# A change to a kernel

A Trainium2 kernel in raw Bass. Each change is traced through the code before it is run; then its result is given, and at the end why.

## The inputs

From the reference program:

~~~python
D_MODEL = 1024
BATCH = 1
SEQ = 512
DEPTH = 2
N_MIXERS = 4
D_FF = 2816
NORM_EPS = 1e-6
N_SUBLAYERS = 3
N_ADA = 3 * N_SUBLAYERS
POOL_WINDOWS = (2, 4, 8, 16)
POOL_GROUP = D_MODEL // len(POOL_WINDOWS)
POOL_MAX_W = max(POOL_WINDOWS)
FOX_HEADS = 16
FOX_HEAD_DIM = D_MODEL // FOX_HEADS
FOX_BLOCK = 128
S5_GROUP = 16
S5_GROUPS = D_MODEL // S5_GROUP
S5_STATE = 64
S5_DT_MIN = 1e-3
S5_DT_MAX = 1e-1
CONV_WIDTH = 3
LAYERS_PER_MIXER = tuple(len(range(m, DEPTH, N_MIXERS)) for m in range(N_MIXERS))
HEAD_DIM = 64
A_HEADS = 8
B_HEADS = 4
DILATED_CONFIGS = ((128, 1), (512, 4), (2048, 16))
MAX_WINDOW = 2048
Q_BLOCK = 128
A_WIDTH = A_HEADS * HEAD_DIM
B_QK_WIDTH = B_HEADS * 2 * HEAD_DIM
B_V_WIDTH = B_HEADS * 2 * HEAD_DIM
ATTN_IN = 3 * A_WIDTH + 2 * B_QK_WIDTH + B_V_WIDTH
ATTN_OUT = A_WIDTH + B_V_WIDTH
ATTN_SPLITS = (A_WIDTH, 2 * A_WIDTH, 3 * A_WIDTH, 3 * A_WIDTH + B_QK_WIDTH, 3 * A_WIDTH + 2 * B_QK_WIDTH)
LRU_WIDTH = D_MODEL
LRU_BLOCKS = 8
def setup_inputs(seed=0):
    out = dict(first_inputs(seed))
    for name, value in second_inputs(seed + 1).items():
        if name != "x":
            out[name + "_2"] = value
    return out
def setup_inputs(seed=0):
    import zlib
    import numpy as np
    out = dict(_drawn_inputs(seed))
    spreads = {}
    factors = {'norm_g': 3.893,
     'pool_scale': 3.228,
     'fox_q_gain': 8.0,
     'fox_k_gain': 8.0,
     'attn_norm_2': 3.626,
     'a_q_norm_2': 32.708,
     'a_k_norm_2': 40.372,
     'b_q_norm_2': 7.292,
     'b_k_norm_2': 7.352,
     'b_sub_norm_2': 157.857,
     'b_lam_q1_2': 32.448,
     'b_lam_k1_2': 200.0,
     'rec_norm_2': 20.439,
     'rec_conv_b_2': 13.783,
     'rec_gate_a_b_2': 58.646,
     'rec_gate_x_b_2': 57.278,
     'ffn_norm_2': 18.45,
     'ffn_conv_b_2': 31.924}
    for name, (base, spread) in spreads.items():
        noise = np.random.default_rng([zlib.crc32(name.encode()), seed]).standard_normal(out[name].shape)
        drawn = base * np.exp(spread * noise) if base else spread * noise
        out[name] = __import__('jax').numpy.asarray(drawn.astype(out[name].dtype))
    for name, factor in factors.items():
        out[name] = (out[name] * factor).astype(out[name].dtype)
    return out
~~~

## The kernel

This version passes the check below. Parts that the changes do not touch are left out, as marked.

~~~python
from contextlib import ExitStack, nullcontext
import numpy as np
import concourse.bass as bass
from concourse import mybir
F32, F32R, BF16, I32 = mybir.dt.float32, mybir.dt.float32r, mybir.dt.bfloat16, mybir.dt.int32
ALU = mybir.AluOpType
ACT = mybir.ActivationFunctionType
S, D, KT = 512, 1024, 8
DFF, FFN2 = 2816, 3072
NSUB = 6
ADA = 3 * D
EPS = 1e-6
RING = 4
HEADS, HD = 16, 64
MASKED = -1e30
RSQRT_SEED = float(0x5F3759DF)
SEG = [0, 128, 384, 768, 1280]
PAIRS = HEADS // 2
# ... lines 19 to 26 left out
COMBINED = 4
FINISHED = {True: (1, 2, 3, 4, 5, 6, 7, 8), False: (1, 2, 3, 5, 4, 6, 7, 8)}
SUM_SLOT = 3
# ... lines 30 to 63 left out
def make_plan(upto=None):
    seq = [("start", {})]
    for s in range(NSUB):
# ... lines 67 to 69 left out
        elif s == 4:
            seq += [("attproj", dict(fox=True)), ("attend", dict(fox=True)), ("project", dict(gate=s, src="attend"))]
        else:
            seq.append(("ffn", dict(gate=s, conv=None, halves=[(6, 12), (5, 10)])))
    seq += [("norm", dict(s=None, gain="attn_norm", gcol=0)), ("attproj", dict(fox=False)),
            ("attend", dict(fox=False)), ("project", dict(gate=None, src="attend")),
# ... lines 76 to 84 left out
    plan = []
    for i, (kind, f) in enumerate(seq):
        normed = i + 1 < len(seq) and seq[i + 1][0] == "norm"
        full = FULL_TILES[kind] if normed else 4
        st = dict(f, kind=kind, full=full, **at)
        plan.append(st)
        add = dict.fromkeys(at, 0)
        if kind == "norm":
            st["full"] = plan[-2]["full"]
# ... lines 94 to 113 left out
        elif kind == "attend":
# ... lines 115 to 123 left out
    for st, after in zip(plan, plan[1:] + [None]):
        st["next"] = after if after is not None and after["kind"] == "norm" else None
    return plan, at["c"]
def chunks_to(nt, t):
    return ((t + 1) * nt + 7) // 8
def build(nc, A, out, upto=None):
    plan, NCH = make_plan(upto)
    ctx = ExitStack()
    with ctx:
        def sb(name, shape, dt=F32, at=None):
            return (at or ctx).enter_context(nc.sbuf_tensor(name, shape, dt))
        def sem(name):
            return ctx.enter_context(nc.semaphore(name))
# ... lines 137 to 139 left out
        X = sb("X", [128, KT, S])
        HH = sb("HH", [128, KT, S], F32R)
        HL = sb("HL", [128, KT, S], F32R)
        with ExitStack() as hidden:
            AH = sb("AH", [128, 12, S], F32R, hidden)
            AL = sb("AL", [128, 12, S], F32R, hidden)
        arena = sb("arena", [128, 12 * 1024])
        with ExitStack() as squares:
            SH = sb("SH", [128, 4, S], F32R, squares)
            SL = sb("SL", [128, 4, S], F32R, squares)
        acc = sb("acc", [128, 2, ADA])
        piece = sb("piece", [128, 1536])
        with ExitStack() as temps:
            WK = sb("WK", [128, 4, S], F32, temps)
            SG = sb("SG", [128, 2, S], F32, temps)
            PR = sb("PR", [128, 2, S], F32, temps)
            HT = sb("HT", [128, 2, S], F32, temps)
# ... lines 157 to 161 left out
        ident = sb("ident", [128, 128])
# ... lines 163 to 165 left out
        ones = sb("ones", [128, 128])
        bones = sb("bones", [128, 128])
        bonesr = sb("bonesr", [128, 128], F32R)
        mod = sb("mod", [128, NSUB, 24])
        st4 = sb("st4", [128, 6, 4])
        sp4 = sb("sp4", [128, 8, KT])
        lam = sb("lam", [128, 8])
        gains = sb("gains", [128, 8])
        NM = sb("NM", [128, 4, 4])
# ... lines 175 to 180 stand in the diff
        KB = arena[:, 4096:8192].rearrange("p (k t) -> p k t", k=KT)
        VB = arena[:, 8192:12288].rearrange("p (k c) -> p k c", k=4)
        XIN = QB.rearrange("p k t -> p (k t)").rearrange("p (a c) -> p a c", a=4)
        ROOT0 = WK[:, 3, :]
        SH0 = HT[:, 1, :]
        ADA0 = arena[:, 4096:12288].rearrange("p (a c) -> p a c", a=8)
        condb = acc[:, 1, 0:1024]
        cond_row = PR[0:1, :, :].rearrange("p a c -> p (a c)")
        ada_tiles = [acc[:, 1, 1024:2048], acc[:, 1, 2048:3072], piece[:, 0:1024]]
        accf = acc[:, :, :].rearrange("p a c -> p (a c)")
        SP_ = accf[:, 0:5120].rearrange("p (s c) -> p s c", s=4)
        OT = accf[:, 5120:6144].rearrange("p (s q w) -> p s q w", s=2, q=4)
        OT_flat = lambda pair: OT[:, pair % 2, :, :].rearrange("p q w -> p (q w)")
# ... lines 194 to 214 left out
        def plain(fox, i):
            return fox or i >= COMBINED
        def tile_of(fox, i):
            return i if fox else SECOND[i]
        def before(pair, a, b):
            n = min(max(pair - PAIRS, 0), COMBINED)
            return a * (pair - n) + b * n
        def t_rounds(fox, i):
            return T_FIRST if fox else T_PLAIN if plain(fox, i) else T_COMBINED
# ... lines 224 to 229 stand in the diff
        bias_in = [sem(f"bias_in{i}") for i in range(4)]
        hi_done, lo_done, chunk_used, bank_free = (sem(n) for n in (
            "hi_done", "lo_done", "chunk_used", "bank_free"))
        ident_in, cond_in, mods_in, rest_in, bands_in = (sem(n) for n in (
            "ident_in", "cond_in", "mods_in", "rest_in", "bands_in"))
        x_in = [sem(f"x_in{i}") for i in range(2)]
        ones_done, identb_done, bonesr_done, first_squares, x_copied, root_kept = (sem(n) for n in (
            "ones_done", "identb_done", "bonesr_done", "first_squares", "x_copied", "root_kept"))
        x_copied_vec, x_copied_late = (sem(n) for n in ("x_copied_vec", "x_copied_late"))
        cond_wide, cond_done, ada0_step, ada_step = (sem(n) for n in (
            "cond_wide", "cond_done", "ada0_step", "ada_step"))
        xt_done, x_ready, sq_ready, sq_added, sq_used, mean_ready = (sem(n) for n in (
            "xt_done", "x_ready", "sq_ready", "sq_added", "sq_used", "mean_ready"))
        tile_done = sem("tile_done")
        seed_ready, root_ready, rb_ready = (sem(n) for n in (
            "seed_ready", "root_ready", "rb_ready"))
        ht_done, hh_done, h_ready, vec_step, act_step = (sem(n) for n in (
            "ht_done", "hh_done", "h_ready", "vec_step", "act_step"))
        gate_act, act_hi, a_ready, conv_base, tap_done, prod = (sem(n) for n in (
            "gate_act", "act_hi", "a_ready", "conv_base", "tap_done", "prod"))
        qk_square, qk_stat, qk_var, qk_root, qk_done, v_half = (sem(n) for n in (
            "qk_square", "qk_stat", "qk_var", "qk_root", "qk_done", "v_half"))
        qk_hi, qk_lo, f_read = (sem(n) for n in ("qk_hi", "qk_lo", "f_read"))
        f_neg, f_exp, f_log, cum_done, cum_out = (sem(n) for n in (
            "f_neg", "f_exp", "f_log", "cum_done", "cum_out"))
        score_done, s_ready, p_ready, tr_done, pt_act, pt_vec = (sem(n) for n in (
# ... lines 256 to 263 stand in the diff
        mixed, mixed_all, pooled = (sem(n) for n in ("mixed", "mixed_all", "pooled"))
        rc_base, rc_tap, rc_conv, rc_hi, rc_ready = (sem(n) for n in (
            "rc_base", "rc_tap", "rc_conv", "rc_hi", "rc_ready"))
        gate_used, gates_done, tanh_done, exp_done, t_read, root_done = (sem(n) for n in (
            "gate_used", "gates_done", "tanh_done", "exp_done", "t_read", "root_done"))
        ix_done, y_done, gelu_ready, y_prod, y_hi = (sem(n) for n in (
            "ix_done", "y_done", "gelu_ready", "y_prod", "y_hi"))
        out_rows, out_vec, out_act, out_done = (sem(n) for n in (
            "out_rows", "out_vec", "out_act", "out_done"))
# ... lines 273 to 291 left out
        def _(sp):
            x_rows = A["x"].rearrange("b (a p) c -> p (b a) c", p=128)
            nmod = COL["pscale"]
            sp.dma_start(ident[:, :], A["ident"]).then_inc(ident_in, 16)
            sp.dma_start(cond_row, A["params"][0:1, NCOL + NBAND:]).then_inc(cond_in, 16)
            for i in range(2):
                sp.dma_start(XIN[:, :, 512 * i:512 * i + 512], x_rows[:, :, 512 * i:512 * i + 512]).then_inc(x_in[i], 16)
            sp.dma_start(par[:, 0:nmod], A["params"][:, 0:nmod]).then_inc(mods_in, 16)
            def load(c, slot):
                sp.dma_start(raw[:, slot, :], A["stream"][c, :, :]).then_inc(raw_full[slot], 16)
            def load_ada0(k):
                for m in (2 * k, 2 * k + 1):
                    if m >= 8:
                        sp.wait_ge(ada0_step, m - 7)
                    j = k if m % 2 else 8 + k
                    sp.dma_start(ADA0[:, m % 8, :], A["stream"][NCH + j, :, :]).then_inc(ada0_in[m % 8], 16)
            load_ada0(0)
            load(0, 0)
            load(1, 1)
            load_ada0(1)
            load_ada0(2)
            load(2, 2)
            load_ada0(3)
            load(3, 3)
            for k in range(4, KT):
                load_ada0(k)
                sp.wait_ge(lo_done, k - 3)
                load(k, k - 4)
                if k == 4:
                    sp.dma_start(par[:, nmod:NCOL], A["params"][:, nmod:NCOL]).then_inc(rest_in, 16)
# ... lines 322 to 336 stand in the diff
            for a in range(4):
                sp.wait_ge(out_vec, a + 1)
                sp.dma_start(rows[:, a, 512:D], XOUT[:, a, 512:D]).then_inc(out_done, 16)
            sp.wait_ge(out_done, 80)
        @block.gpsimd
        def _(pl):
            steps = [0]
            def pool_link(ins):
                steps[0] += 1
# ... lines 346 to 349 left out
            for m, (s, j) in enumerate(ADA_ORDER):
                if m >= ADA_RING:
                    pl.wait_ge(ada_step, m + 1 - ADA_RING)
                pl.dma_start(ada_tiles[m % ADA_RING], A["stream"][NCH + s * NADA + j, :, :]).then_inc(ada_in[m % ADA_RING], 16)
            for st in plan:
                if st["kind"] == "attend":
                    if st["fox"]:
                        pl.wait_ge(rest_in, 48)
                        pl.wait_ge(cum_done, 1)
                        for qt in range(4):
                            pl.dma_start(negcum[:, SEG[qt]:SEG[qt + 1]], HT[0:HEADS, 0, 0:128 * (qt + 1)]).then_inc(cum_out, 16)
                        pl.wait_ge(cum_out, 64)
                    for i in range(PAIRS):
# ... lines 363 to 367 left out
                        for u in range(2):
                            h, slot = 2 * tile_of(st["fox"], i) + u, 2 * (pair % 2) + u
                            if st["fox"]:
                                pl.dma_start(TB[slot], negcum[h:h + 1, :].broadcast_to((128, SEG[4]))).then_inc(bias_in[slot], 16)
                            else:
                                table = h if h < 8 else 8 + (h - 8) // 2
                                pl.dma_start(TB[slot], A["alibi"][table, :, :]).then_inc(bias_in[slot], 16)
                        for u in range(2) if st["fox"] else ():
                            slot = 2 * (pair % 2) + u
                            pl.wait_ge(bias_in[slot], 16 * (i // 2 + 1))
                            for qt in range(4):
                                diagonal = TB[slot][:, SEG[qt + 1] - 128:SEG[qt + 1]]
                                ins = pl.tensor_tensor(diagonal, diagonal, maskf[:, :], ALU.add)
                            ins.then_inc(bias_masked, 1)
                        if not st["fox"] and i >= COMBINED:
                            k = i - COMBINED
                            v, y, t = pst[:, 0, :], RS[:, k % 2, :], pst[:, 1, :]
                            pl.wait_ge(sub_summed, 4 * k + 4)
# ... lines 386 to 410 left out
        def _(act):
            at = dict(split=0)
            F = nc.scalar.activation
            def split(c, dc=0):
# ... lines 415 to 418 left out
                F(wh[:, r, :], raw[:, r, :], ACT.Copy).then_inc(hi_done, 1)
            def split_until(n):
                while at["split"] < min(n, NCH):
# ... lines 422 to 427 left out
            F(identb[:, :], ident[:, :], ACT.Copy).then_inc(identb_done, 1)
# ... lines 429 to 432 left out
            def late_constants():
                act.wait_ge(rest_in, 48)
                F(bonesr[:, :], bones[:, :], ACT.Copy).then_inc(bonesr_done, 1)
# ... lines 436 to 439 left out
            def x_copy(k):
                act.wait_ge(xt_done, k + 1)
                F(X[:, k, :], PS[k // 4][:, k % 4, :], ACT.Copy).then_inc(x_copied if k < 4 else x_copied_late, 1)
# ... lines 443 to 445 left out
            def square(nm, k, h=None):
# ... lines 447 to 453 left out
                slot = (i - 1) % 3 if i >= 1 and k else SUM_SLOT
                F(WK[:, slot, cols(h)], X[:, k, cols(h)], ACT.Square).then_inc(sq_ready, 1)
# ... lines 456 to 459 left out
            def h_hi(nm, j):
# ... lines 461 to 468 left out
                else:
                    F(HH[:, k, cols(h)], src, ACT.Copy).then_inc(hh_done, 1)
# ... lines 471 to 499 left out
            def pair_exp(pair, i, rounds):
                n = 0
                for rnd, qts in enumerate(ROUNDS):
                    for u in range(2):
                        for qt in qts:
# ... lines 505 to 507 left out
                            slot = 2 * (pair % 2) + u
                            act.wait_ge(s_ready, 8 * pair + n)
                            if n == 1 and pair >= 2:
                                act.wait_ge(rz_ready, pair - 1)
                            seg = SP_[:, slot, SEG[qt]:SEG[qt + 1]]
                            F(seg, seg, ACT.Exp, bias=NM[:, slot, qt:qt + 1], scale=-1.0,
                              accum_out=Z[:, slot, qt:qt + 1]).then_inc(p_ready, 1)
            def hidden_group(st, e, g, c_end, cv, j, dt, it):
# ... lines 516 to 534 left out
                F(dst, PR[:, :, :], ACT.Copy).then_inc(act_hi, 1)
            for st in plan:
                kind, c, g = st["kind"], st["c"], st["g"]
                if kind == "norm":
                    m = st["m"]
                    if m == 0:
# ... lines 541 to 544 left out
                        F(ROOT0.rearrange("p (h t) -> p h t", h=2), root_bank(PS[0], None), ACT.Copy).then_inc(root_kept, 1)
# ... lines 546 to 567 left out
                elif kind == "ffn":
                    e, cv, j = st["e"], st["cv"], 0
                    c_last = c + sum(4 * ng + nt for ng, nt in st["halves"])
                    for ng, nt in st["halves"]:
                        pairs = ng // 2
                        if st is plan[2] and c == st["c"]:
# ... lines 574 to 582 left out
                        with act.Fori(0, pairs) if pairs else nullcontext(0) as it:
# ... lines 584 to 595 left out
                        if st is plan[2] and c < c_last - nt:
# ... lines 597 to 604 left out
                elif kind == "poolmix":
                    for part in range(2):
                        act.wait_ge(chunk_used, c + part + 1)
                        F(ZT[:, 0:2, 512 * part:512 * part + 512], PS[(g + part) % 2][:, 0:2, :], ACT.Copy).then_inc(mixed, 1)
# ... lines 609 to 615 left out
                elif kind == "attproj":
                    def square_hi(idx, t):
                        act.wait_ge(qk_square, idx + 1)
                        F(SH[:, t, :], WK[:, t, :], ACT.Copy).then_inc(qk_hi, 1)
                    for i in range(4):
# ... lines 621 to 633 left out
                        for t in range(4):
                            F(dst[:, t, :], PS[g % 2][:, t, :], ACT.Copy).then_inc(act_step, 1)
# ... lines 636 to 650 left out
                        c, g = c_end, g + 1
                    split_until(c + 4 + RING)
                    pair_exp(st["a"] // 2, 0, (0, 1))
                    split_until(c + 7 + RING)
                    pair_exp(st["a"] // 2, 0, (2,))
                    act.wait_ge(chunk_used, c + 8)
                    F(VB[:, 2:4, 512:1024], PS[(g + 1) % 2][:, 2:4, :], ACT.Copy).then_inc(v_half, 1)
                elif kind == "attend":
                    p0, fox = st["a"] // 2, st["fox"]
# ... lines 660 to 672 stand in the diff
                        if 1 <= i <= PAIRS:
                            b = p0 + i - 1
                            if b >= 1:
                                act.wait_ge(pv_done, b)
                            m = 0
                            for r, (bank, mine) in enumerate(t_rounds(fox, i - 1)):
                                n = min(4, 10 * (1 + plain(fox, i - 1)) - m)
                                if mine:
                                    act.wait_ge(tr_done, before(b, 5, 3) + r + 1)
                                    F(PTS[:, m:m + n, :], attend_bank(bank, g)[:, 0:128 * n], ACT.Copy).then_inc(pt_act, 1)
                                m += n
                        if 1 <= i < PAIRS:
                            pair_exp(p0 + i, i, (2,))
                        if 2 <= i <= PAIRS + 1:
                            b = p0 + i - 2
                            act.wait_ge(pv_read, b + 1)
                            if plain(fox, i - 2):
                                F(HH[:, tile_of(fox, i - 2), :], OT_flat(b), ACT.Copy).then_inc(o_hi, 1)
                            else:
                                if i >= 3:
                                    act.wait_ge(sub_summed, 4 * (i - 2))
                                if i >= 4:
                                    act.wait_ge(sub_root, i - 3)
                                for qt in range(4):
                                    F(SQ_JUNK[:, qt, :], OT[:, b % 2, qt, :], ACT.Square, accum_out=SZ[:, b % 2, qt:qt + 1])\
                                        .then_inc(sub_summed, 1)
                elif kind == "rec":
# ... lines 700 to 704 left out
                    def rec_hi(t):
                        act.wait_ge(rc_conv, t + 1)
                        F(AH[:, t, :], WK[:, t % 4, :], ACT.Copy).then_inc(rc_hi, 1)
# ... lines 708 to 726 left out
                    def bank_read(done, n, order):
                        act.wait_ge(done, n)
# ... lines 729 to 741 left out
                    def y_high(t):
                        act.wait_ge(y_prod, t + 1)
                        F(HH[:, t, :], gelu_at(t // 4)[:, t % 4, :], ACT.Copy).then_inc(y_hi, 1)
# ... lines 745 to 790 left out
                elif kind == "finish":
                    act.wait_ge(xt_done, KT + 2)
                    for a in range(4):
                        F(XOUT[:, a, 512:D], PS[g % 2][:, a, :], ACT.Copy).then_inc(out_act, 1)
# ... lines 795 to 805 left out
        def _(dve):
# ... lines 807 to 812 left out
            def split(c, dc=0):
                r = c % RING
                dve.wait_ge(hi_done, dc + (c + 1))
                TT(wl[:, r, :], raw[:, r, :], wh[:, r, :].bitcast(F32), ALU.subtract).then_inc(lo_done, 1)
# ... lines 817 to 820 left out
            def rsqrt(y, v, t, last=None):
                link(TS(y.bitcast(I32), v.bitcast(I32), -0.5, RSQRT_SEED, ALU.mult, ALU.add))
                for i in range(3):
# ... lines 824 to 826 left out
                    if i == 2 and last is not None:
                        ins.then_inc(last, 1)
# ... lines 829 to 1033 left out
            def pair_scores(pair, i, fox, g, rounds):
                if 0 in rounds and i >= 2:
                    dve.wait_ge(tr_done, before(pair - 1, 5, 3))
                for rnd, qts in enumerate(ROUNDS):
                    for u in range(2) if rnd in rounds else ():
                        slot = 2 * (pair % 2) + u
                        if rnd == 0 and fox:
                            dve.wait_ge(bias_masked, 2 * pair + u + 1)
                        elif rnd == 0:
                            dve.wait_ge(bias_in[slot], 16 * (4 + i // 2 + 1))
                        dve.wait_ge(score_done, 6 * pair + 2 * rnd + u + 1)
                        for qt in qts:
                            w, o = 128 * (qt + 1), (128 if qt == 2 else 0)
                            nc.vector.tensor_tensor_reduce(
                                SP_[:, slot, SEG[qt]:SEG[qt + 1]], attend_bank(u + 2 * (rnd == 1), g)[:, o:o + w],
                                TB[slot][:, SEG[qt]:SEG[qt + 1]], -1.0, 3e38,
                                ALU.add, ALU.min, NM[:, slot, qt:qt + 1]).then_inc(s_ready, 1)
            def pair_sums(pair, i, fox):
                slot = 2 * (pair % 2)
                dve.wait_ge(p_ready, 8 * pair + 8)
                if plain(fox, i):
                    nc.vector.reciprocal(rz[:, slot:slot + 2, :], Z[:, slot:slot + 2, :]).then_inc(rz_ready, 1)
                    return
                link(nc.vector.reciprocal(rz[:, slot:slot + 2, :], Z[:, slot:slot + 2, :]))
                link(TS(rz[:, slot + 1, :], rz[:, slot + 1, :], lam[:, 5:6], None, ALU.mult))
                TT(rz[:, slot + 1, :], rz[:, slot + 1, :], Z[:, slot, :], ALU.mult).then_inc(rz_ready, 1)
                dve.wait_ge(rz_ready, pair + 1)
                for qt in (3, 2, 1, 0):
                    first, second = (SP_[:, slot + u, SEG[qt]:SEG[qt + 1]] for u in range(2))
                    STT(first, second, rz[:, slot + 1, qt:qt + 1], first, ALU.mult, ALU.add).then_inc(combined, 1)
# ... lines 1064 to 1087 left out
            for st in plan:
# ... lines 1089 to 1147 left out
                elif kind == "ffn":
# ... lines 1149 to 1152 left out
                    for ng, nt in st["halves"]:
                        if ada:
                            paired = st is plan[2] and c == st["c"]
# ... lines 1156 to 1162 left out
                            for u in range(2 if paired else 0, ng):
                                for i in range(4):
                                    split_until(c + RING + 1 + i)
                                    n = (2 if i < 3 else 1) if st is plan[2] else 1 if i < 3 else 2
# ... lines 1167 to 1173 left out
                        with dve.Fori(0, pairs) if pairs else nullcontext(0) as it:
# ... lines 1175 to 1218 left out
                elif kind == "attproj":
                    for i in range(4):
                        c += 4
                        if st["fox"] and i == 0:
# ... lines 1223 to 1235 left out
                            nc.vector.tensor_tensor_scan(HT[0:HEADS, 0, :], ones[0:HEADS, 0:1].broadcast_to((HEADS, S)), p,
# ... lines 1237 to 1260 left out
                    split_until(c + 4 + RING)
                    pair_scores(st["a"] // 2, 0, st["fox"], g + 2, (0, 1))
                    split_until(c + 7 + RING)
                    pair_scores(st["a"] // 2, 0, st["fox"], g + 2, (2,))
                    dve.wait_ge(chunk_used, c + 8)
                    nc.vector.tensor_copy(VB[:, 0:2, 512:1024], PS[(g + 1) % 2][:, 0:2, :]).then_inc(v_half, 1)
                    dve.wait_ge(v_half, 2 if st["fox"] else 4)
                    dve.sem_inc(bank_free, 1)
# ... lines 1269 to 1288 stand in the diff
                                    dve.wait_ge(o_turned, i - 3)
                                TT(OT[:, b % 2, :, :], attend_bank(6, g).rearrange("p (q w) -> p q w", q=4),
                                   rz[:, 2 * (b % 2), :].unsqueeze(2).broadcast_to((128, 4, 128)), ALU.mult)\
                                    .then_inc(pv_read, 1)
                        if 1 <= i < PAIRS:
                            pair_scores(p0 + i, i, fox, g, (2,))
                        if 3 <= i and not plain(fox, i - 3):
                            b = p0 + i - 3
                            ot = OT[:, b % 2, :, :]
                            dve.wait_ge(sub_root, i - 3 + 1)
                            TT(ot, ot, RS[:, b % 2, :].unsqueeze(2).broadcast_to((128, 4, 128)), ALU.mult)\
                                .then_inc(sub_normed, 1)
                        if 4 <= i < 4 + COMBINED and not fox:
                            k = SECOND[i - 4]
                            dve.wait_ge(o_hi, p0 + FINISHED[fox][i - 4])
                            STT(HL[:, k, :], attend_bank(TURN_BANK, g), gains[:, 6:7], HH[:, k, :].bitcast(F32),
                                ALU.mult, ALU.subtract).then_inc(o_ready, 1)
                        if 1 <= i <= PAIRS:
                            b = p0 + i - 1
# ... lines 1308 to 1310 left out
                            for r, (bank, on_act) in enumerate(t_rounds(fox, i - 1)):
                                n = min(4, 10 * (1 + plain(fox, i - 1)) - m)
                                if not on_act:
                                    dve.wait_ge(tr_done, before(b, 5, 3) + r + 1)
                                    nc.vector.tensor_copy(PTS[:, m:m + n, :], attend_bank(bank, g)[:, 0:128 * n])\
                                        .then_inc(pt_vec, 1)
                                m += n
                        if 2 <= i <= PAIRS + 1 and plain(fox, i - 2):
                            k = tile_of(fox, i - 2)
                            dve.wait_ge(o_hi, p0 + FINISHED[fox][i - 2])
                            TT(HL[:, k, :], OT_flat(p0 + i - 2), HH[:, k, :].bitcast(F32), ALU.subtract)\
                                .then_inc(o_ready if i - 2 < KT - 1 else bank_free, 1)
                elif kind == "rec":
                    c0 = c
                    def y_lo(t):
                        dve.wait_ge(y_hi, t + 1)
                        TT(HL[:, t, :], gelu_at(t // 4)[:, t % 4, :], HH[:, t, :].bitcast(F32), ALU.subtract)\
                            .then_inc(o_ready, 1)
                    def rec_tap(t, tap):
# ... lines 1330 to 1334 left out
                        y = WK[:, t % 4, sh:S]
                        STT(y, PS[(g0 + t // 4) % 2][:, t % 4, 0:S - sh], par[:, col:col + 1], y, ALU.mult, ALU.add)\
# ... lines 1337 to 1414 left out
        def _(pe):
            MM = nc.tensor.matmul
            def unit(c, half, g, operands, first, last, dc=0, swap=False, lo_after=None, signal=None, after_halves=False):
                r = c % RING
                if half == 0:
                    pe.wait_ge(lo_done, dc + (c + 1))
# ... lines 1421 to 1429 left out
                else:
                    for j in range(4):
# ... lines 1432 to 1437 left out
                        for i, (l, x) in enumerate(trio):
                            mm = MM(PS[g % 2][:, j, :], l, x, start=(first and i == 0), stop=(last and i == 2),
                                    skip_group_check=after_halves)
# ... lines 1441 to 1462 left out
            def halved_units(c, g, nm, inserts, skip_after):
                ps, m = PS[g % 2], nm["m"]
                for h in range(2):
                    for k in range(m):
                        cc, at_ = c + k // 2 + (k > skip_after), nm["h"] + h * m + k + 1
                        if k % 2 == 0:
                            pe.wait_ge(lo_done, cc + 1)
                        hh, hl = HH[:, k, cols(h)], HL[:, k, cols(h)]
                        first = h == 0 and k == 0
# ... lines 1472 to 1497 left out
            def keep_busy(g, n):
                for _ in range(n):
                    MM(PS[g % 2][:, 1, :], identb[:, :], identb[:, :].unsqueeze(1).broadcast_to((128, 4, 128)),
                       start=True, stop=True, skip_group_check=True)
            def square_sums(nm, h):
                ps = PS[nm["g"] % 2]
                pe.wait_ge(sq_added, nm["sa"] + x_parts(nm).index((7, h)))
                for a in (2 * h, 2 * h + 1):
                    mm = MM(ps[:, 2 + h, STAT + a:STAT + a + 1], WK[:, SUM_SLOT, 128 * a:128 * a + 128], ones[:, 0:1],
                            start=True, stop=True, skip_group_check=True)
                mm.then_inc(sq_used, 1)
            def first_pair(c, g, nm):
                def part(u, r, k, w, x, start, stop):
                    for j in range(4):
                        o = 512 * (k % 2) + 128 * j
                        mm = MM(PS[(g + u) % 2][:, j, :], w[:, r, o:o + 128], x[:, k, :], start=start, stop=stop)
                    return mm
                def high(u, k):
# ... lines 1516 to 1518 left out
                    pe.wait_ge(lo_done, cc + 1)
# ... lines 1520 to 1537 left out
            def spread_root(nm, h):
                ps, halves = PS[nm["g"] % 2], (h,) if nm["n"] else (0, 1)
                pe.wait_ge(root_ready, norm_at(nm, h))
                for a in (a for half in halves for a in (2 * half, 2 * half + 1)):
                    o = 128 * (a % 2)
                    mm = MM(ps[:, 2 + a // 2, o:o + 128], st4[:, 1, a:a + 1].broadcast_to((128, 128)), ident[:, :],
                            start=True, stop=True, skip_group_check=True)
                mm.then_inc(rb_ready, 1)
            def turn_back(g, half):
# ... lines 1547 to 1550 left out
                for a in range(4):
                    for k in range(4):
                        mm = nc.tensor.transpose(PS[g % 2][:, a, 128 * k:128 * k + 128],
                                                 X[:, 4 * half + k, 128 * a:128 * a + 128], ident[:, :])
                mm.then_inc(xt_done, 1)
            def last_rows(st, c, g, nt):
                pe.wait_ge(bank_free, g - 1)
                for k in range(nt):
                    r, w = (c + k // 2) % RING, slice(512 * (k % 2), 512 * (k % 2) + 512)
                    if k % 2 == 0:
                        pe.wait_ge(lo_done, c + k // 2 + 1)
                    for a in range(4):
                        t = slice(128 * a, 128 * a + 128)
                        for i, (l, x) in enumerate(((AH[:, k, t], wh[:, r, w]), (AH[:, k, t], wl[:, r, w]),
                                                    (AL[:, k, t], wh[:, r, w]))):
                            mm = MM(PS[g % 2][:, a, :], l, x, start=(k == 0 and i == 0), stop=(k == nt - 1 and i == 2))
# ... lines 1567 to 1574 left out
            def tilewise(st, c, g, nt, operand, ready=None):
# ... lines 1576 to 1578 left out
                for t, h in order:
                    if h == 1:
                        pe.wait_ge(x_ready, x_count(nm, x_parts(nm).index((4 + t, 0))))
                    for k in range(nt):
                        b = t * nt + k
                        r = (c + b // 8) % RING
                        if b % 8 == 0 or k == 0:
                            pe.wait_ge(lo_done, c + b // 8 + 1)
# ... lines 1587 to 1596 left out
                        for i, (l, x) in enumerate(((wh[:, r, w], xh), (wh[:, r, w], xl), (wl[:, r, w], xh))):
                            mm = MM(PS[g % 2][:, t, cols(h)], l, x, start=(k == 0 and i == 0),
                                    stop=(k == nt - 1 and i == 2), skip_group_check=True)
# ... lines 1600 to 1603 left out
            def score_mms(pair, k, g, rounds):
                for rnd, qts in enumerate(ROUNDS):
                    for qt in qts if rnd in rounds else ():
                        w, o = 128 * (qt + 1), (128 if qt == 2 else 0)
                        for u in range(2):
                            rows = slice(64 * u, 64 * u + 64)
                            mm = MM(attend_bank(u + 2 * (rnd == 1), g)[:, o:o + w], QB[rows, k, 128 * qt:128 * qt + 128],
                                    KB[rows, k, 0:w], start=True, stop=True, skip_group_check=True)
                            if qt == qts[-1]:
                                mm.then_inc(score_done, 1)
# ... lines 1614 to 1629 stand in the diff
                        for u in range(2):
                            at_, n = 10 * u + KT_AT[kt], 4 - kt
                            mm = MM(bank[64 * u:64 * u + 64, 128 * kt:512], VB[:, kt, col + 64 * u:col + 64 * u + 64],
                               PTS[:, at_:at_ + n, :].rearrange("p n q -> p (n q)"), start=(kt == 0), stop=(kt == 3),
                               skip_group_check=True)
                else:
                    for qt in range(4):
                        for kt in range(qt + 1):
# ... lines 1638 to 1643 stand in the diff
                    blocks = [(u, kt, qt) for u in range(2) for kt, qt in BLOCKS]
                else:
                    pe.wait_ge(combined, 4 * (i + 1))
                    blocks = [(0, kt, qt) for kt, qt in BLOCKS]
# ... lines 1648 to 1653 stand in the diff
                        pe.wait_ge(pt_act, before(pair, 2, 2) + 1)
                    if r == 4 and not fox:
                        pe.wait_ge(pt_vec, before(pair, 3, 1) + 1)
                    for m, (u, kt, qt) in enumerate(blocks[4 * r:4 * r + 4]):
                        mm = nc.tensor.transpose(attend_bank(bank, g)[:, 128 * m:128 * m + 128],
                                                 SP_[:, 2 * (pair % 2) + u, SEG[qt] + 128 * kt:SEG[qt] + 128 * kt + 128],
                                                 ident[:, :])
                    mm.then_inc(tr_done, 1)
            def turn_pair(pair, i, fox, g):
                pe.wait_ge(sub_normed, i + 1)
                if i:
                    pe.wait_ge(o_ready, KT - 1 + FINISHED[fox][i - 1])
                for qt in range(4):
                    mm = nc.tensor.transpose(attend_bank(TURN_BANK, g)[:, 128 * qt:128 * qt + 128],
                                             OT[:, pair % 2, qt, :], ident[:, :])
                mm.then_inc(o_turned, 1)
# ... lines 1670 to 1673 left out
            for st in plan:
                kind, c, g, n = st["kind"], st["c"], st["g"], st["n"]
                h_ready_at = lambda k: [(h_ready, st["h"] - KT + k + 1)]
                nm = plan[plan.index(st) - 1] if kind in ("ffn", "attproj", "rec", "poolmix") else None
                if kind == "start":
                    pe.wait_ge(ones_done, 1)
                    pe.wait_ge(cond_in, 16)
                    for i in range(2):
                        mm = MM(PS[1][:, 2 + i, :], ones[0:1, :], PR[0:1, i, :], start=True, stop=True,
                                skip_group_check=True)
# ... lines 1684 to 1687 left out
                    for k in range(KT):
# ... lines 1689 to 1692 left out
                        for a in range(4):
                            mm = nc.tensor.transpose(PS[k // 4][:, k % 4, 128 * a:128 * a + 128],
                                                     XIN[:, a, 128 * k:128 * k + 128], ident[:, :])
# ... lines 1696 to 1702 left out
                elif kind == "ffn":
                    e = st["e"]
                    c_last = c + sum(4 * ng + nt for ng, nt in st["halves"])
                    for ng, nt in st["halves"]:
                        pairs, e2 = ng // 2, e
                        if nm:
                            if st is plan[2]:
# ... lines 1710 to 1714 left out
                        with pe.Fori(0, pairs) as it:
# ... lines 1716 to 1721 left out
                        for half in range(2):
                            if half == 1 and c + nt // 2 == c_last and st is plan[-2]:
# ... lines 1724 to 1730 left out
                elif kind == "poolmix":
                    for h in range(2):
                        for part in range(2):
                            pe.wait_ge(lo_done, c + part + 1)
# ... lines 1735 to 1739 left out
                            for kk in range(4):
                                k, w = 4 * part + kk, slice(256 * kk, 256 * kk + 256)
                                pe.wait_ge(h_ready, nm["h"] + KT * h + k + 1)
                                for a in (2 * h, 2 * h + 1):
                                    o, t = ps[:, a, 256 * (kk // 2):256 * (kk // 2) + 256], slice(128 * a, 128 * a + 128)
                                    for i, (l, x) in enumerate(((HH[:, k, t], wh[:, r, w]), (HH[:, k, t], wl[:, r, w]),
                                                                (HL[:, k, t], wh[:, r, w]))):
                                        mm = MM(o, l, x, start=(kk == 0 and i == 0), stop=(kk == 3 and i == 2),
                                                skip_group_check=True)
# ... lines 1749 to 1756 left out
                    def pool(d, h=None):
                        half, j, o = d // 4, d % 4, d // 2 * 2 * BAND
                        for b in {None: (0, 1, 2, 3), 0: (0, 1), 1: (1, 2, 3)}[h]:
# ... lines 1760 to 1762 left out
                            mm = MM(PS[(g + 2 + half) % 2][:, j, 128 * b + lo:128 * b + hi], ZT[:, b, 128 * d:128 * d + 128],
                                    bands[:, w + lo:w + hi], start=(b == (1 if h else 0)),
                                    stop=(b == (1 if h == 0 else 3)), skip_group_check=True)
# ... lines 1766 to 1779 left out
                elif kind == "attproj":
                    q = st["q"]
                    def stat(gq, ts, idx):
                        def go():
                            pe.wait_ge(bonesr_done, 1)
                            for t in ts:
                                pe.wait_ge(qk_lo, idx + t + 1)
                                MM(PS[gq % 2][:, t, :], bonesr[:, :], SH[:, t, :], start=True, stop=False)
                                MM(PS[gq % 2][:, t, :], bonesr[:, :], SL[:, t, :], start=False, stop=True).then_inc(qk_stat, 1)
                        return go
                    def forget(c=c, g=g):
                        pe.wait_ge(bank_free, g)
                        pe.wait_ge(h_ready, st["h"])
                        pe.wait_ge(lo_done, c + 4)
                        r = (c + 3) % RING
                        for k in range(KT):
                            w = slice(128 * k, 128 * k + 128)
                            for i, (l, x) in enumerate(((wh[:, r, w], HH[:, k, :]), (wh[:, r, w], HL[:, k, :]),
                                                        (wl[:, r, w], HH[:, k, :]))):
                                mm = MM(PS[(g + 1) % 2][:, 0, :], l, x, start=(k == 0 and i == 0), stop=(k == KT - 1 and i == 2))
# ... lines 1800 to 1822 left out
                            inserts = None
                        c, g = c + 4 + with_forget, g + 1
                elif kind == "attend":
                    p0, fox = st["a"] // 2, st["fox"]
                    for i in range(PAIRS + 2):
                        if 1 <= i < PAIRS:
                            pe.wait_ge(s_ready, 8 * (p0 + i))
                            score_mms(p0 + i, tile_of(fox, i), g, (0, 1))
                        if i >= 2:
# ... lines 1832 to 1837 stand in the diff
                        if 1 <= i <= PAIRS:
                            transposes(p0 + i - 1, i - 1, fox, g)
                        if i >= 3 and not plain(fox, i - 3):
                            turn_pair(p0 + i - 3, i - 3, fox, g)
                elif kind == "project":
                    if st["src"] == "attend":
                        ga = g - 1
                        attended = plan[plan.index(st) - 1]
                        pe.wait_ge(pv_read, attended["a"] // 2 + PAIRS)
                        order = range(KT) if attended["fox"] else SECOND
                        def ready(k):
                            if k == KT - 1:
                                return [(bank_free, ga + 1)]
                            return [(o_ready, st["o"] - (KT - 1) + max(k + 1, KT - 2))]
                    else:
                        order = range(KT)
                        def ready(k):
                            return [(o_ready, st["o"] - KT + k + 1)]
# ... lines 1856 to 1966 left out
    at, to = np.arange(128)[:, None], np.arange(BAND)[None]
# ... lines 1968 to 1974 left out
def _tables():
    ident = np.eye(128, dtype=np.float32)
# ... lines 1977 to 1986 left out
        for qt in range(4):
            alibi[h, :, SEG[qt]:SEG[qt + 1]] = b[128 * qt:128 * qt + 128, 0:128 * (qt + 1)]
    return ident, mask, bones, alibi
def kernel(**inputs):
# ... lines 1991 to 1993 left out
    ident, mask, bones, alibi = _tables()
# ... lines 1995 to 2003 left out
~~~

## The check

Each version is built for the chip and then run in the instruction-level simulator with its race detector on. The run must end, and the outputs must be finite and agree with the reference within bounds. A version can fail by a data race, a semaphore race, a deadlock, NaN or inf, wrong values, a read of memory that it has not written, or a refusal by the build. The simulator fills memory that was never written with NaN and refuses most reads of bytes that still belong to an earlier tile.

## Change 1, to the kernel above

~~~diff
--- before.py
+++ after.py
@@ -175,6 +175,7 @@
         Z = sb("Z", [128, 4, 4])
         rz = sb("rz", [128, 4, 4])
         SZ = sb("SZ", [128, 2, 4])
+        rz_rows = sb("rz_rows", [8, 2, 128])
         RS = sb("RS", [128, 2, 4])
         pst = sb("pst", [128, 2, 4])
         QB = arena[:, 0:4096].rearrange("p (k t) -> p k t", k=KT)
@@ -224,6 +225,7 @@
         def attend_bank(b, g):
             return PS[(g + b // 4) % 2][:, b % 4, :]
         negcum = nc.dram_tensor("negcum", (HEADS, SEG[4]), F32, kind="Internal").ap()
+        recips = [nc.dram_tensor(f"recips{n}", (2, 4, 128), F32, kind="Internal").ap() for n in range(2 * PAIRS - COMBINED)]
         raw_full = [sem(f"raw_full{r}") for r in range(RING)]
         ada0_in = [sem(f"ada0_in{i}") for i in range(8)]
         ada_in = [sem(f"ada_in{i}") for i in range(ADA_RING)]
@@ -256,8 +258,10 @@
             "score_done", "s_ready", "p_ready", "tr_done", "pt_act", "pt_vec"))
         pv_done, pv_read, sub_normed, o_turned, o_hi, o_ready = (sem(n) for n in (
             "pv_done", "pv_read", "sub_normed", "o_turned", "o_hi", "o_ready"))
-        bias_masked, rz_ready, combined, sub_summed, rz_spread, rz_copied = (sem(n) for n in (
-            "bias_masked", "rz_ready", "combined", "sub_summed", "rz_spread", "rz_copied"))
+        bias_masked, rz_ready, combined, sub_summed, rz_turned, rz_row = (sem(n) for n in (
+            "bias_masked", "rz_ready", "combined", "sub_summed", "rz_turned", "rz_row"))
+        rz_out = sem("rz_out")
+        rz_in = [sem(f"rz_in{i}") for i in range(2)]
         pool_step, sub_root = (sem(n) for n in ("pool_step", "sub_root"))
         lam_dot, lam_exp, sp_neg, sp_exp = (sem(n) for n in (
             "lam_dot", "lam_exp", "sp_neg", "sp_exp"))
@@ -322,15 +326,43 @@
                     sp.dma_start(maskf[:, :], A["mask"]).then_inc(rest_in, 16)
                     sp.dma_start(bones[:, :], A["bones"]).then_inc(rest_in, 16)
             sp.dma_start(bands[:, 0:NBAND], A["params"][:, NCOL:NCOL + NBAND]).then_inc(bands_in, 16)
-            rounds = NCH // RING
-            if rounds > 2:
-                with sp.Fori(2, rounds) as i:
-                    for r in range(RING):
-                        sp.wait_ge(lo_done, i * RING + (r + 1 - RING))
-                        load(i * RING + r, r)
-            for c in range(max(rounds, 2) * RING, NCH):
-                sp.wait_ge(lo_done, c + 1 - RING)
-                load(c, c % RING)
+            def load_chunks(a, b):
+                first, last = min(-(-a // RING), b // RING), b // RING
+                for c in range(a, min(first * RING, b)):
+                    sp.wait_ge(lo_done, c + 1 - RING)
+                    load(c, c % RING)
+                if first < last:
+                    with sp.Fori(first, last) as i:
+                        for r in range(RING):
+                            sp.wait_ge(lo_done, i * RING + (r + 1 - RING))
+                            load(i * RING + r, r)
+                for c in range(max(last * RING, a), b):
+                    sp.wait_ge(lo_done, c + 1 - RING)
+                    load(c, c % RING)
+            def spread_sums(pair, i, fox, st):
+                n = before(pair, 1, 0)
+                row = recips[n]
+                sp.wait_ge(rz_row, n + 1)
+                sp.dma_start(row.rearrange("u q p -> (u q) p"), rz_rows[:, n % 2, :])\
+                    .then_inc(rz_out, 16)
+                sp.wait_ge(rz_out, 16 * (n + 1))
+                if not fox:
+                    sp.wait_ge(o_turned, min(i - 1, COMBINED))
+                if i >= 2 and plain(fox, i - 2):
+                    sp.wait_ge(o_ready, st["o"] + FINISHED[fox][i - 2])
+                for u in range(2):
+                    sp.dma_start(OT_flat(pair)[64 * u:64 * u + 64, :],
+                                 row[u:u + 1, :, :].rearrange("u q p -> u (q p)").broadcast_to((64, S)))\
+                        .then_inc(rz_in[n % 2], 16)
+            done = 2 * RING
+            for st in plan:
+                if st["kind"] == "attend":
+                    load_chunks(done, st["c"] + RING + 3)
+                    done = st["c"] + RING + 3
+                    for i in range(PAIRS):
+                        if plain(st["fox"], i):
+                            spread_sums(st["a"] // 2 + i, i, st["fox"], st)
+            load_chunks(done, NCH)
             rows = out[0].rearrange("(a p) c -> p a c", p=128)
             sp.wait_ge(out_rows, 1)
             sp.dma_start(rows[:, :, 0:512], XOUT[:, :, 0:512]).then_inc(out_done, 16)
@@ -660,13 +692,15 @@
                     for i in range(PAIRS + 2):
                         if 1 <= i < PAIRS:
                             pair_exp(p0 + i, i, (0,))
-                        if 2 <= i <= PAIRS + 1 and plain(fox, i - 2):
-                            act.wait_ge(rz_spread, before(p0 + i - 1, 1, 0))
-                            if not fox:
-                                act.wait_ge(o_turned, min(i - 3, COMBINED))
-                            F(OT_flat(p0 + i - 2), attend_bank(7, g), ACT.Copy).then_inc(rz_copied, 1)
                         if 1 <= i < PAIRS:
                             pair_exp(p0 + i, i, (1,))
+                        if 1 <= i <= PAIRS and plain(fox, i - 1):
+                            n = before(p0 + i - 1, 1, 0)
+                            act.wait_ge(rz_turned, n + 1)
+                            if n >= 2:
+                                act.wait_ge(rz_out, 16 * (n - 1))
+                            F(rz_rows[:, n % 2, :], attend_bank(7, g)[0:8, 0:128], ACT.Copy)\
+                                .then_inc(rz_row, 1)
                         if 4 <= i < 4 + COMBINED and not fox:
                             act.wait_ge(o_turned, i - 4 + 1)
                             F(HH[:, SECOND[i - 4], :], attend_bank(TURN_BANK, g), ACT.Copy, scale=gains[:, 6:7]).then_inc(o_hi, 1)
@@ -1269,20 +1303,21 @@
                 elif kind == "attend":
                     p0, fox = st["a"] // 2, st["fox"]
                     for i in range(PAIRS + 2):
+                        if 1 <= i <= PAIRS and plain(fox, i - 1):
+                            pair_sums(p0 + i - 1, i - 1, fox)
                         if 1 <= i < PAIRS:
                             pair_scores(p0 + i, i, fox, g, (0,))
                         if 1 <= i <= PAIRS and not plain(fox, i - 1):
                             pair_sums(p0 + i - 1, i - 1, fox)
                         if 1 <= i < PAIRS:
                             pair_scores(p0 + i, i, fox, g, (1,))
-                        if 1 <= i <= PAIRS and plain(fox, i - 1):
-                            pair_sums(p0 + i - 1, i - 1, fox)
                         if 2 <= i <= PAIRS + 1:
                             b = p0 + i - 2
                             dve.wait_ge(pv_done, b + 1)
                             if plain(fox, i - 2):
                                 o = OT_flat(b)
-                                dve.wait_ge(rz_copied, before(b + 1, 1, 0))
+                                n = before(b, 1, 0)
+                                dve.wait_ge(rz_in[n % 2], 32 * (n // 2 + 1))
                                 TT(o, attend_bank(6, g), o, ALU.mult).then_inc(pv_read, 1)
                             else:
                                 if i >= 4:
@@ -1614,16 +1649,6 @@
             def value_mms(pair, i, fox, g):
                 bank, slot, col = attend_bank(6, g), 2 * (pair % 2), 128 * tile_of(fox, i)
                 pe.wait_ge(pt_act, before(pair + 1, 2, 2))
-                if plain(fox, i):
-                    pe.wait_ge(rz_ready, pair + 1)
-                    if not fox:
-                        pe.wait_ge(pt_vec, before(pair, 3, 1) + 2)
-                    for qt in range(4):
-                        for u in range(2):
-                            mm = MM(attend_bank(7, g)[64 * u:64 * u + 64, 128 * qt:128 * qt + 128],
-                                    rz[:, slot + u, qt:qt + 1].broadcast_to((128, 64)), ident[:, :],
-                                    start=True, stop=True, skip_group_check=True)
-                    mm.then_inc(rz_spread, 1)
                 pe.wait_ge(pt_vec, before(pair + 1, 3, 1))
                 if plain(fox, i):
                     for kt in range(4):
@@ -1638,6 +1663,11 @@
                             mm = MM(bank[:, 128 * qt:128 * qt + 128], PTS[:, KT_AT[kt] + qt - kt, :], VB[:, kt, col:col + 128],
                                     start=(kt == 0), stop=(kt == qt), skip_group_check=True)
                 mm.then_inc(pv_done, 1)
+            def turn_recips(pair, g):
+                slot = 2 * (pair % 2)
+                pe.wait_ge(rz_ready, pair + 1)
+                MM(attend_bank(7, g)[0:8, 0:128], rz[:, slot:slot + 2, :].rearrange("p u q -> p (u q)"), ident[:, :],
+                   start=True, stop=True, skip_group_check=True).then_inc(rz_turned, 1)
             def transposes(pair, i, fox, g):
                 if plain(fox, i):
                     pe.wait_ge(p_ready, 8 * pair + 8)
@@ -1648,6 +1678,8 @@
                 for r, (bank, _) in enumerate(t_rounds(fox, i)):
                     if bank == 6 and r < 3 and pair >= 1:
                         pe.wait_ge(pv_read, pair)
+                    if bank == 7 and plain(fox, i):
+                        pe.wait_ge(rz_row, before(pair, 1, 0) + 1)
                     if r == 4 and fox:
                         pe.wait_ge(pt_act, before(pair, 2, 2) + 1)
                     if r == 3 and not fox:
@@ -1832,6 +1864,9 @@
                             value_mms(p0 + i - 2, i - 2, fox, g)
                         if 1 <= i < PAIRS:
                             pe.wait_ge(s_ready, 8 * (p0 + i) + 4)
+                        if 1 <= i <= PAIRS and plain(fox, i - 1):
+                            turn_recips(p0 + i - 1, g)
+                        if 1 <= i < PAIRS:
                             score_mms(p0 + i, tile_of(fox, i), g, (2,))
                         if i == 1:
                             pe.wait_ge(bank_free, g)
~~~

### Trace

1. Hunks in order.
- SBUF `rz_rows` [8,2,128] is added, 1024 bytes per partition.
- Twelve DRAM tensors `recips` (2,4,128) are added.
- `rz_spread`/`rz_copied` become `rz_turned`/`rz_row`; `rz_out` and `rz_in[2]` are new.
- SP: chunk loads go through `load_chunks`, with `spread_sums` writing `OT_flat(pair)` during attend.
- ACT: the bank 7 to OT copy is removed; a copy of bank 7 [0:8, 0:128] to `rz_rows` is added.
- DVE: plain `pair_sums` moves ahead of `pair_scores(0)`; the multiply waits on `rz_in`.
- PE: eight spread matmuls and their waits leave `value_mms`; `turn_recips` is added, and transposes into bank 7 wait on `rz_row`.

2. Indices. `n = before(pair,1,0)`: fox pairs 0..7 give 0..7. Non-fox plain pairs are 12..15, and `pair - 4` gives 8..11. The list holds 2*8-4 = 12. n and pair have equal parity, so OT slot, `rz_rows` slot and `rz_in` index agree.

3. Do layout and values match? `turn_recips` computes rz.T @ ident, with K=128 and M=8. Row 4u+q, column p holds rz[p, slot+u, q]. DRAM `row` is (u,q,p), and the read flattens (q p) to 512 columns over 64 partitions at 64u. The removed matmuls placed the same value at partitions 64u.., columns 128*qt+p. Operands are F32 in SBUF and output goes to PSUM. The DMAs touch only SBUF and DRAM. ACT reads PSUM and writes SBUF. All are legal.

4. Is bank 7 free when `turn_recips` writes? At PE trip i it follows `value_mms(i-2)`, which waits for `pt_act` `before(pair+1, 2, 2)` and `pt_vec` `before(pair+1, 3, 1)`: every PTS copy of pair i-2. This covers i=5 too, where i-2=3 is combined. At i=1 in fox there is no value_mms, and `pe.wait_ge(bank_free, g)` comes later. Bank 7 is then bank 3 of the second V half, read by ACT into `VB[:, 2:4, 512:1024]`. But `turn_recips` waits `rz_ready` 1, which DVE raises after its own `dve.wait_ge(v_half, 2 if st["fox"] else 4)`; that count includes the ACT copy. Ordered.

5. Could TURN_BANK be 7? Its definition is left out. The removed wait `pt_vec, before(pair, 3, 1) + 2`, before bank 7 was written, indicates that plain non-fox transposes use bank 7. The r==3 and r==4 reuse waits fit three transpose banks, leaving another for turning. No conflict is shown by printed lines.

6. Bank 7 after the write: ACT waits `rz_turned` n+1 and copies; PE waits `rz_row` n+1 before transposing there. ACT's copy precedes its PTS copies, and PE issues `turn_recips` before transposes. No cycle.

7. `rz_rows` reuse. For n>=2 ACT waits `rz_out` 16*(n-1), meaning DMAs 0..n-2 ended. SP waits `16 * (n + 1)` after each store before it issues the next, so a later DMA cannot fill this count. That wait also puts the DRAM write before both broadcast reads, as the Trainium skill's DMA page requires of a dependent DMA.

8. `rz_in`: two DMAs add 32 per n. DVE waits 32*(n//2+1): n=0 gives 32, n=2 gives 64, n=11 gives 192. Can n+2 increments arrive early? They need `rz_ready` of pair+2, issued at DVE trip pair+3, after the `rz_in` wait for pair at trip pair+2. The full count is always what is awaited.

9. OT reuse. Fox i=2: `o_ready` >= o+1, pair 0's HL subtract, itself after the ACT HH copy through `o_hi`. i=7: o+6, pair 5. Non-fox i=4: plain(2) is false, `o_turned` >= 3 covers combined pair 2. i=5: 4 covers pair 3. i=6: FINISHED[4]=4; o_ready increments run combined 0,1,2, then plain 4, so 4 is exact. i=7: 6 is combined 3, then plain 5. The project's `st["o"] - (KT-1)` agrees with seven increments per attend. For pairs 0 and 1, the old ada tile at accf 5120:6144 precedes through DVE order and `rz_ready`.

10. rz and Z reuse. DVE overwrites rz for pair+2 after the `rz_in` wait for pair, which follows `rz_turned`. Pair 12's rz write at trip 5 follows DVE's own reads of pair 10 and the wait chain of trip 4. ACT still waits `rz_ready, pair - 1` before refilling Z.

11. Does the earlier `pair_sums` block? At DVE trip i it needs `p_ready` of pair i-1, from ACT trip i-1 round 2. That needs DVE scores of trip i-1 and PE transposes of pair i-2; the latter may need `pv_read` through pair i-3, hence `rz_in` of i-3. SP needs `rz_row` from ACT trip i-2 and HL of pair i-5 from DVE trip i-3. Everything points backwards. Spread 4 needs turn_pair(2) of PE trip 5 and is consumed at DVE trip 6. Spread 5 needs turn_pair(3) of trip 6 and is consumed at trip 7. No cycle.

12. Can chunk loads stall? Let E be attend's c. ACT and DVE run `split_until(c + 7 + RING)` with E = c+8, so E+3 chunks are split before attend pair work finishes starting. SP loads through index E+6, whose wait is `lo_done` >= E+3: met exactly. SP then serves spreads; attend's printed lines need no later chunk, and the next split, E+3, is already loaded.

13. `load_chunks` arithmetic: a=8 gives first=2 as before. For a=4m+1, the head covers 4m+1..4m+3, the loop covers whole fours, the tail the rest. For b within a's own four, first=last=b//RING, the head is empty and the tail begins at a. No chunk is skipped or doubled, and slots stay c % RING.

14. Space grows 1 KiB; the SBUF total cannot be formed, since the definitions of `raw`, `PTS` and others are left out. Three more semaphores stay under the 256 on the core, of which some are reserved, on the printed lists. Whether left-out lines still name `rz_spread` is not visible; the printed uses are all replaced.

15. The forecast is a pass. The riskiest new access is SP's DMA into OT across the change from combined to plain pairs, closed by `sp.wait_ge(o_turned, min(i - 1, COMBINED))` and the `o_ready` wait. Next is bank 7 at i=1, closed by the `v_half` wait before `rz_ready`. The remaining risk is the unseen SBUF total and transpose bank table.

Verdict before the run: it passes the check (chance of passing: 82 in 100).

### Result

The version passed the check. It also gave the right result on a Trainium2 chip.

## Why change 1 passed

A near version failed with a semaphore race:

~~~text
SemaphoreRace: SP (I-150) increments semaphore 196:rz_in from 32 to 48 and is not ordered after DVE (I-6230)'s wait for it >= 32, which can be met by SP (I-145) (incremented it to 16), SP (I-146) (incremented it to 32) and also by SP (I-146) (incremented it to 32) and this update: on hardware the wait may pass after either.
~~~

From that version to this one:

~~~diff
--- before.py
+++ after.py
@@ -261,5 +261,6 @@
         bias_masked, rz_ready, combined, sub_summed, rz_turned, rz_row = (sem(n) for n in (
             "bias_masked", "rz_ready", "combined", "sub_summed", "rz_turned", "rz_row"))
-        rz_out, rz_in = (sem(n) for n in ("rz_out", "rz_in"))
+        rz_out = sem("rz_out")
+        rz_in = [sem(f"rz_in{i}") for i in range(2)]
         pool_step, sub_root = (sem(n) for n in ("pool_step", "sub_root"))
         lam_dot, lam_exp, sp_neg, sp_exp = (sem(n) for n in (
@@ -353,5 +354,5 @@
                     sp.dma_start(OT_flat(pair)[64 * u:64 * u + 64, :],
                                  row[u:u + 1, :, :].rearrange("u q p -> u (q p)").broadcast_to((64, S)))\
-                        .then_inc(rz_in, 16)
+                        .then_inc(rz_in[n % 2], 16)
             done = 2 * RING
             for st in plan:
@@ -1316,5 +1317,6 @@
                             if plain(fox, i - 2):
                                 o = OT_flat(b)
-                                dve.wait_ge(rz_in, 32 * before(b + 1, 1, 0))
+                                n = before(b, 1, 0)
+                                dve.wait_ge(rz_in[n % 2], 32 * (n // 2 + 1))
                                 TT(o, attend_bank(6, g), o, ALU.mult).then_inc(pv_read, 1)
                             else:
@@ -1677,5 +1679,5 @@
                     if bank == 6 and r < 3 and pair >= 1:
                         pe.wait_ge(pv_read, pair)
-                    if r == 3 and fox:
+                    if bank == 7 and plain(fox, i):
                         pe.wait_ge(rz_row, before(pair, 1, 0) + 1)
                     if r == 4 and fox:
~~~

The easiest place to break is the count that lets DVE multiply by the broadcast reciprocals.

In the near version both `OT` broadcasts of every n increment one `rz_in`, and DVE waits `32 * before(b + 1, 1, 0)`, which is 32 for n=0. DVE raises `rz_ready` for pair 1 at the top of trip 2, before its n=0 wait in that trip. SP can therefore finish the n=1 store and issue its first broadcast. That is the increment from 32 to 48 in the message, which nothing orders after the wait for 32 or after the two increments that wait counts.

The Trainium skill's DMA page gives the chip rule: a later DMA's early engine completions can fill an earlier DMA's count, so each in-flight slot needs its own semaphore.

The passing version uses `rz_in[n % 2]` and `32 * (n // 2 + 1)`. The n=1 increments go to the other semaphore. The next ones on the same semaphore belong to n+2. They need `rz_row` n+3, hence `rz_turned`, hence the `rz_ready` that DVE raises at trip pair+3, after its wait at trip pair+2. The two broadcasts of one n still share a semaphore, but the wait asks for their full sum of 32. The last hunk between the two versions is a separate change: PE's wait on `rz_row` moves from `r == 3 and fox` to every plain round into bank 7. The message does not concern it.

The trace in hindsight. The forecast was right. Step 8 decided it: it asked whether n+2 could increment early and closed that with `rz_ready` at DVE trip pair+3, after the wait at trip pair+2. Recounted, the waits are 32 for n=0, 64 for n=2 and 192 for n=11. Step 5 inferred from a removed wait that the turn bank is not 7, since its table is left out. Step 9's old ada tile, step 12's E = c+8 and step 14's space total also leaned on unprinted lines. The pass settles the build's space doubt, and for the simulated schedule the bank doubt. The chip run gave the right result, though one correct run does not prove order.

To carry over. When DMAs for alternating slots signal a consumer on one semaphore, check that each increment for the next slot is ordered after the wait for the present one, or after the increments that wait counts. For a semaphore per slot, trace the chain from that wait, or from the increments it counts, to the slot's next increment.
